# A change to a kernel

A Trainium2 kernel in Tile. Each change is traced through the code before it is run; then its result is given, and at the end why.

## The inputs

From the reference program:

~~~python
D_MODEL = 1024
BATCH = 1
SEQ = 2048
DEPTH = 1
DEC_BATCH = 1
DEC_SEQ = 32
PAST_LEN = 512
CHUNK = 64
D_MIX = D_MODEL
D_POOL = D_MIX // 2
D_HG = D_MIX - D_POOL
POOL_WINDOWS = (2, 4, 8, 16)
N_POOL_GROUPS = len(POOL_WINDOWS)
POOL_GROUP = D_POOL // N_POOL_GROUPS
POOL_HIST = max(POOL_WINDOWS) - 1
HG_HEAD_DIM = 128
HG_HEADS = D_HG // HG_HEAD_DIM
D_IN = D_POOL + 4 * D_HG
D_FF = -(-8 * D_MODEL // (3 * 256)) * 256
EPS = 1e-6
kernel_name = "hymba_pool_hgrn2_stream_step"
_drawn_inputs = setup_inputs
def setup_inputs(seed: int = 0) -> dict:
    key = jax.random.key(seed)
    ks = jax.random.split(key, 20)
    f32 = jnp.float32
    def nrm(k, shape, scale):
        return jax.random.normal(k, shape, f32) * scale
    return {
        "x_prompt": nrm(ks[0], (BATCH, SEQ, D_MODEL), 1.0),
        "x_sample": nrm(ks[1], (DEC_BATCH, DEC_SEQ, D_MODEL), 1.0),
        "cache_pool": nrm(ks[2], (DEPTH, DEC_BATCH, POOL_HIST, D_POOL), 1.0),
        "state_hgrn": nrm(ks[3], (DEPTH, DEC_BATCH, HG_HEADS, HG_HEAD_DIM, HG_HEAD_DIM), 0.5),
        "g_pre_mix": 1.0 + nrm(ks[4], (DEPTH, D_MODEL), 0.05),
        "w_in": nrm(ks[5], (DEPTH, D_MODEL, D_IN), D_MODEL ** -0.5),
        "w_pool": nrm(ks[6], (DEPTH, N_POOL_GROUPS, POOL_GROUP, POOL_GROUP), POOL_GROUP ** -0.5),
        "pool_scale": 1.0 + nrm(ks[7], (DEPTH, D_POOL), 0.05),
        "lb_logits": nrm(ks[8], (DEPTH + 1, D_HG), 0.5),
        "g_hg_norm": 1.0 + nrm(ks[9], (DEPTH, HG_HEAD_DIM), 0.05),
        "w_out": nrm(ks[10], (DEPTH, D_MIX, D_MODEL), D_MIX ** -0.5),
        "g_post_mix": 1.0 + nrm(ks[11], (DEPTH, D_MODEL), 0.05),
        "g_pre_ffn": 1.0 + nrm(ks[12], (DEPTH, D_MODEL), 0.05),
        "w_gate": nrm(ks[13], (DEPTH, D_MODEL, D_FF), D_MODEL ** -0.5),
        "w_up": nrm(ks[14], (DEPTH, D_MODEL, D_FF), D_MODEL ** -0.5),
        "w_down": nrm(ks[15], (DEPTH, D_FF, D_MODEL), D_FF ** -0.5),
        "g_post_ffn": 1.0 + nrm(ks[16], (DEPTH, D_MODEL), 0.05),
    }
def setup_inputs(seed=0):
    import zlib
    import numpy as np
    out = dict(_drawn_inputs(seed))
    spreads = {}
    factors = {}
    for name, (base, spread) in spreads.items():
        noise = np.random.default_rng([zlib.crc32(name.encode()), seed]).standard_normal(out[name].shape)
        drawn = base * np.exp(spread * noise) if base else spread * noise
        out[name] = __import__('jax').numpy.asarray(drawn.astype(out[name].dtype))
    for name, factor in factors.items():
        out[name] = (out[name] * factor).astype(out[name].dtype)
    return out
~~~

## The kernel

This version passes the check below. Parts that the changes do not touch are left out, as marked.

~~~python
from contextlib import ExitStack
import numpy as np
import concourse.bass as bass
import concourse.tile as tile
from concourse import mybir
F32 = mybir.dt.float32
F32R = mybir.dt.float32r
BF16 = mybir.dt.bfloat16
I32 = mybir.dt.int32
AF = mybir.ActivationFunctionType
ALU = mybir.AluOpType
PSUM = bass.MemoryType.PSUM
P = 128
D = 1024
KD = D // P
# ... lines 16 to 20 left out
NS = 32
# ... lines 22 to 24 left out
NU = 39
NT = 22
NSB = 4
STEP = 1900.0
LOOK = 1
LOOKRAW = 2
TMAX = HALF + NS
CHUNK = 128
NCH = HALF // CHUNK
C_ID = 0
C_MASK = P
NGRP = 6
C_RC = C_MASK + NGRP * 16
C_I4 = C_RC + 4 * 16
C_END = C_I4 + NS
# ... lines 40 to 46 stand in the diff
    s = np.arange(P) % 32
    t = np.arange(32)
    m = []
    ev, od = t[0::2], t[1::2]
    m.append(s[:, None] == ev[None, :])
    m.append((s[:, None] == od[None, :]) | (s[:, None] == od[None, :] - 1))
    for lev in (1, 2, 3, 4):
        h = 1 << lev
        tr = t[(t // h) % 2 == 1]
        m.append((s[:, None] // (2 * h) == tr[None, :] // (2 * h)) & ((s[:, None] // h) % 2 == 0))
    for i, mm in enumerate(m):
        c[:, C_MASK + 16 * i:C_MASK + 16 * (i + 1)] = mm.astype(np.float32)
    for g, w in enumerate(WINDOWS):
        c[:, C_RC + 16 * g:C_RC + 16 * (g + 1)] = 1.0 / np.minimum(np.arange(16) + 1, w).astype(np.float32)[None, :]
    c[:, C_I4:C_I4 + NS] = (s[:, None] == t[None, :]).astype(np.float32)
    return c
def body(tc, ins, outs, cst):
    nc = tc.nc
    ctx = ExitStack()
    with ctx:
# ... lines 67 to 69 left out
        SP = ctx.enter_context(tc.tile_pool(name="sp", bufs=2))
        MM = ctx.enter_context(tc.tile_pool(name="mm", bufs=4, space=PSUM))
# ... lines 72 to 75 left out
        def xtile(name, shape=None):
            return UP.tile(shape or [P, TMAX], F32R, tag="u", name=name)
        def mmbank(name="mmb"):
            return MM.tile([P, 512], F32, tag="mm", name=name)
        def axbank(name="axb"):
            return AX.tile([P, 512], F32, tag="ax", name=name)
        def small(name, shape, bufs=4, dt=F32):
            return SP.tile(shape, dt, tag=name, name=name, bufs=bufs)
        def t2(name, shape=None, dt=F32):
            return TP.tile(shape or [P, 512], dt, tag="t", name=name)
        cons = CP.tile([P, C_END], F32, name="cons")
        x_first = []
        rows = t2("rows", [32, P])
        nc.vector.memset(rows, 0.0)
        for i in range(2):
            xt = ztile("xt", [P, D])
            nc.sync.dma_start(out=xt, in_=ins["x_prompt"][0, i * P:(i + 1) * P, :])
            x_first.append((xt, P))
# ... lines 94 to 104 left out
        w_gate = ins["w_gate"][0]
        w_up = ins["w_up"][0]
        w_down = ins["w_down"][0]
        vec = CP.tile([P, 32], F32, name="vec")
        vps = axbank("vps")
        nc.tensor.transpose(vps[:, 0:32], rows, ident[0:32, 0:32])
        nc.vector.tensor_copy(vec, vps[:, 0:32])
        g_pre, g_ffn, p_scale, g_hg = vec[:, 0:8], vec[:, 8:16], vec[:, 16:20], vec[:, 28:29]
        lbt = CP.tile([P, 5, 4], F32, name="lbt")
        lb, oml = lbt[:, 3], lbt[:, 4]
        def gate_bounds():
            la, lz = vec[:, 20:24], vec[:, 24:28]
            nc.vector.tensor_tensor(lbt[:, 0], la, lz, ALU.max)
            nc.vector.tensor_tensor(lbt[:, 1], la, lbt[:, 0], ALU.subtract)
# ... lines 119 to 151 left out
        def mm(out, l, r, start, stop, ns, more=False):
            nc.tensor.matmul(out, l, r, start=start, stop=stop, skip_group_check=more)
            Pace.t += ns
        def rcost(n):
            return max(107.0, n / 2.4 + 2.5)
        class Task:
            def __init__(self, gen, delay=0.0, after=None):
                self.gen, self.ready, self.after, self.done = gen, Pace.t + delay, after, False
                Pace.tasks.append(self)
            def step(self):
                try:
                    self.ready = Pace.t + next(self.gen)
                except StopIteration:
                    self.done = True
                    Pace.tasks.remove(self)
            def finish(self):
                if self.after is not None and not self.after.done:
                    self.after.finish()
                while not self.done:
                    self.step()
# ... lines 172 to 177 left out
        def split(raw):
            hi, lo = [], []
# ... lines 180 to 187 left out
        def raw_cols(w, c0):
            raw = ztile("wraw", [P, KD * P])
            nc.sync.dma_start(out=raw.rearrange("p (k c) -> p k c", c=P), in_=w[:, c0:c0 + P].rearrange("(k p) c -> p k c", p=P))
            return raw
        def raw_rows2(w, k, c0):
            raw = ztile("wrow", [P, 2 * 512])
            nc.sync.dma_start(out=raw.rearrange("p (k c) -> p k c", c=512),
                              in_=w[k * P:(k + 2) * P, c0:c0 + 512].rearrange("(k p) c -> p k c", p=P))
            return raw
        def raw_down(j):
            raw = ztile("wdr", [P, D])
# ... lines 199 to 205 left out
        def want(fn):
            Stream.items.append(fn)
        def ahead(n):
            its = Stream.items
            while Stream.nraw < min(n + LOOKRAW, len(its)):
                its[Stream.nraw] = its[Stream.nraw]()
                Stream.nraw += 1
            while Stream.nsplit < min(n, len(its)):
# ... lines 214 to 223 left out
        def gemm_cols(w, act, n0, n1, ps):
            _, hi, lo = w
# ... lines 226 to 228 left out
            for k, (ah, al) in enumerate(act):
                wh, wl = (x[k // 4][:, (k % 4) * P:(k % 4 + 1) * P] for x in (hi, lo))
                for a, b in ((wh, ah), (wh, al), (wl, ah)):
                    mm(ps[:, 0:n], a, b[:, n0:n1], i == 0, i == cnt - 1, rcost(n))
                    i += 1
                poll()
        def sumsq(src, r, st):
            junk = SP.tile([P, D], BF16, tag="junk", name="junk", bufs=1)
            nc.scalar.activation(junk[0:r, 0:src.shape[1]], src, AF.Square, accum_out=st)
        def rstd_of(st, r, split2=False):
            if split2:
                nc.gpsimd.tensor_scalar(st[0:r, 2:3], st[0:r, 1:2], 1.0 / D, st[0:r, 2:3], ALU.mult, ALU.add)
            else:
                nc.gpsimd.tensor_scalar(st[0:r, 2:3], st[0:r, 0:1], 1.0 / D, EPS, ALU.mult, ALU.add)
# ... lines 243 to 247 left out
        def to_channels(tiles, dst, gcol, col0, seen=None, which=()):
            n = P * len(tiles)
            per = 512 // n
            for k0 in range(0, KD, per):
                ps = axbank("tps")
                for kk in range(per):
                    for i, xn in enumerate(tiles):
                        c = kk * n + i * P
                        nc.tensor.transpose(ps[:, c:c + P], xn[:, (k0 + kk) * P:(k0 + kk + 1) * P], ident)
                        tick(107)
                for kk in range(per):
                    k = k0 + kk
                    src = ps[:, kk * n:(kk + 1) * n]
                    hi, lo = dst[k]
                    nc.scalar.activation(hi[:, col0:col0 + n], src, AF.Copy, scale=gcol[:, k:k + 1])
                    nc.vector.scalar_tensor_tensor(lo[:, col0:col0 + n], src, gcol[:, k:k + 1],
                                                   hi[:, col0:col0 + n].bitcast(F32), ALU.mult, ALU.subtract)
                if seen is not None:
# ... lines 266 to 273 stand in the diff
                        c = kk * 256 + i * P
                        nc.tensor.transpose(ps[:, c:c + P], xn[:, (2 * kp + kk) * P:(2 * kp + kk + 1) * P], ident)
# ... lines 276 to 313 stand in the diff
            for k in range(KD):
                nc.tensor.transpose(ps[:, k * NS:(k + 1) * NS], xn[0:NS, k * P:(k + 1) * P], ident[0:NS, 0:NS])
                tick(60)
            nc.vector.tensor_tensor(raw, ps[:, 0:KD * NS].rearrange("p (k t) -> p k t", t=NS),
                                    gcol.unsqueeze(2).broadcast_to([P, KD, NS]), ALU.mult)
            for k in range(KD if dst else 0):
                hi, lo = dst[k]
                nc.scalar.copy(hi[:, HALF:TMAX], raw[:, k])
                nc.vector.tensor_tensor(lo[:, HALF:TMAX], raw[:, k], hi[:, HALF:TMAX].bitcast(F32), ALU.subtract)
        def sample_sum(dst, ps, nq):
            nc.scalar.copy(dst, ps[0:32, :])
            for q in range(1, nq):
                nc.vector.tensor_tensor(dst, ps[32 * q:32 * q + 32, :], dst, ALU.add)
        def sample_mm(ps, i, n, l, r):
            q = i % 4
            mm(ps[32 * q:32 * q + 32, :], l, r, i < 4, i >= n - 4, 215.0)
# ... lines 330 to 333 left out
        def make_half(B):
            S = Half()
            S.B = B
            S.T = TMAX if B else HALF
            S.tok0 = HALF if B else 0
            S.blocks = [(0, 352), (352, 704), (704, 1056)] if B else [(0, 512), (512, 1024)]
            return S
        def front_norm(S, tg):
            def channels():
                if S.hT is None:
                    S.hT = [(xtile(f"hThi{k}"), xtile(f"hTlo{k}")) for k in range(KD)]
                    if S.B:
                        S.hsr = SP.tile([P, KD, NS], F32, tag="hs", name="hsr", bufs=1)
                        S.ysr = SP.tile([P, KD, NS], F32, tag="ysr", name="ysr", bufs=1)
            early = not S.B and tg == 0
            xs = list(x_first) if early else []
            if early:
                ahead(0)
            for i in range(len(xs), 4):
                xt = ztile("xt", [P, D])
                r0 = S.tok0 + (tg * 4 + i) * P
                nc.sync.dma_start(out=xt, in_=x_p[r0:r0 + P, :])
                xs.append((xt, P))
            if S.B and tg == 1:
                xq = ztile("xts", [NS, D])
                nc.sync.dma_start(out=xq, in_=x_s)
                xs.append((xq, NS))
            yield 1000.0 if S.B else 0.0
            if early:
                channels()
                for a in (0, 2):
                    for xt, r in xs[a:a + 2]:
                        st = new_stat()
                        sumsq(xt, r, st[0:r, 0:1])
                        nc.vector.tensor_scalar(xt, xt, rstd_of(st, r), None, ALU.mult)
                    yield 2000.0
                    yield from to_channels([x for x, _ in xs[a:a + 2]], S.hT, g_pre, a * P, S.seen[tg], (a // 2,))
                return
            rs = []
            for xt, r in xs:
                st = new_stat()
                sumsq(xt, r, st[0:r, 0:1])
                rs.append(rstd_of(st, r))
            for (xt, r), q in zip(xs, rs):
                nc.vector.tensor_scalar(xt, xt, q, None, ALU.mult)
            xq = xs[4][0] if len(xs) > 4 else None
            xs = [x for x, _ in xs[:4]]
            yield 8000.0 if S.B else 6000.0
            channels()
            yield from to_channels(xs, S.hT, g_pre, tg * 512, S.seen[tg], (0, 1))
            if xq is not None:
# ... lines 385 to 398 left out
        def values(S, tg):
# ... lines 400 to 403 left out
            sps = axbank("vsps") if smp else None
            early = not S.B and tg == 0
# ... lines 406 to 409 left out
            for k, tiles in steps:
                if k not in ws:
                    ws[k] = take(1 if early else 2)
                raw, hi, lo = ws[k]
# ... lines 414 to 417 left out
                for kk in range(2):
                    ah, al = S.hT[k + kk]
                    cs = slice(kk * 512, kk * 512 + 512)
# ... lines 421 to 472 left out
        def put_y(S, k, cols, raw):
            hi, lo = S.y[k]
            nc.scalar.copy(hi[:, cols], raw)
            nc.vector.tensor_tensor(lo[:, cols], raw, hi[:, cols].bitcast(F32), ALU.subtract)
        def hgrn(S, H, h):
            B, T = S.B, S.T
# ... lines 479 to 487 left out
            def group(goff, src, pick, n=16):
                for c, j, out in blks:
                    c0 = c * P + 32 * j
# ... lines 491 to 494 left out
            def merge(m, tcur):
                nonlocal toff
                L = 1 << m
# ... lines 498 to 508 left out
            def masked(dst, bank, row0, col0, nch, r):
                bv = bank[row0:row0 + r, col0:col0 + 96 * nch].rearrange("p (c x) -> p c x", x=96)
                for i in range(NGRP):
                    mk = cons[row0:row0 + r, C_MASK + 16 * i:C_MASK + 16 * i + 16].bitcast(I32).unsqueeze(1).broadcast_to([r, nch, 16])
                    src = bv[:, :, 16 * i:16 * i + 16]
                    if i == 1 or i == 2:
                        src = bv[:, :, 16:48].rearrange("p c (b y) -> p c b y", y=4)[:, :, :, 2 * i - 2:2 * i]
# ... lines 516 to 522 left out
                    else:
                        L = 1 << (i - 1)
                        o = dst.rearrange("p c (a two l) -> p c a two l", two=2, l=L)[:, :, :, 1, :]
                        mk = mk.rearrange("p c (a l) -> p c a l", l=L)
                        src = src.rearrange("p c (a l) -> p c a l", l=L)
# ... lines 528 to 546 left out
            for c in range(NCH):
                o = 384 + (c % 4) * 32
                for j in (0, 2):
                    c0 = c * P + 32 * j
# ... lines 551 to 591 left out
            for sb in range(2):
                kps = axbank("kps")
                for c in range(4):
                    c0 = (sb * 4 + c) * P
# ... lines 596 to 635 left out
            if B:
# ... lines 637 to 649 left out
                s1 = small("S0", [P, P], bufs=2)
# ... lines 651 to 670 left out
        def pool_window(S, g, e_t, es):
# ... lines 672 to 690 left out
            else:
                nc.vector.tensor_copy(es[:, 0:HIST], shist[:, g, 0:HIST])
                s1, s2 = small("es1", [P, 48], bufs=2), small("es2", [P, 48], bufs=2)
                S.ds[g] = s2 if w in (2, 8) else s1
                window(es, NS, (s1, s2), S.ds[g], False)
        def pool_mix(S, g, e_t, es):
            S.y[g] = (ztile("yhi", dt=F32R), ztile("ylo", dt=F32R))
            d_t = S.d[g]
            for sbk in range(2):
                ps = axbank("pps")
                mm(ps, wpool[:, g, :], d_t[:, sbk * 512:(sbk + 1) * 512], True, True, 858.0)
                hi, lo = S.y[g]
# ... lines 703 to 720 left out
        def project(S, tg):
            tcB[0] = S.B
            smp = S.B and tg == 1
            yms = [ztile("ym", [P, D]) for _ in range(4)]
            yss = ztile("yms", [NS, D]) if smp else None
            sts = [new_stat() for _ in range(5 if smp else 4)]
            for dh in range(2):
                ds = slice(dh * 512, dh * 512 + 512)
                pss = [mmbank("ops") for _ in range(3)] + [axbank("ops")]
                sps = axbank("osps") if smp else None
                for ki in range(0, KD, 2):
                    k = KORDER[ki]
                    raw, hi, lo = take(2)
                    if k == 6:
                        S.hgrn.finish()
                    elif k == 2:
                        S.pools[2].finish()
                    elif k == 0:
                        S.pools[0].finish()
                    for kk in range(2):
                        ah, al = S.y[k + kk]
                        cs = slice(kk * 512, kk * 512 + 512)
                        for i in range(4):
                            ts = slice((tg * 4 + i) * P, (tg * 4 + i + 1) * P)
                            for n, (a, b) in enumerate(((ah, hi[kk]), (ah, lo[kk]), (al, hi[kk]))):
                                mm(pss[i], a[:, ts], b, ki + kk == 0 and n == 0, ki + kk == KD - 1 and n == 2, rcost(512))
                            poll()
                        if smp:
                            sample_mm(sps, ki + kk, KD, S.ysr[:, k + kk, :], raw[:, cs])
                if dh == 0 and tg == 1:
                    S.post[0].finish()
                for i in range(4):
                    nc.vector.tensor_tensor(yms[i][:, ds], pss[i], S.gpm[:, ds], ALU.mult)
                    sumsq(pss[i], P, sts[i][:, dh:dh + 1])
                if smp:
                    sample_sum(yss[:, ds], sps, 4)
                    sumsq(yss[:, ds], NS, sts[4][0:NS, dh:dh + 1])
                    nc.gpsimd.tensor_tensor(yss[:, ds], yss[:, ds], S.gpm[0:NS, ds], ALU.mult)
                if dh == 0:
                    for i in range(5 if smp else 4):
                        r = P if i < 4 else NS
                        nc.gpsimd.tensor_scalar(sts[i][0:r, 2:3], sts[i][0:r, 0:1], 1.0 / D, EPS, ALU.mult, ALU.add)
            S.post.append(Task(post(S, tg, yms, yss, sts), 0.0, after=S.post[-1] if S.post else None))
        def post(S, tg, yms, yss, sts):
            if tg == 0:
                S.F = {}
                if S.B:
                    S.hs2 = SP.tile([P, KD, NS], F32, tag="hs", name="hs2", bufs=1)
            its = []
            for i in range(5 if yss is not None else 4):
                ym, r = (yms[i], P) if i < 4 else (yss, NS)
                r0 = S.tok0 + (tg * 4 + i) * P if i < 4 else SEQ
                xsrc = x_p[r0:r0 + P, :] if i < 4 else x_s
                its.append((ym, r, r0, xsrc, sts[i], rstd_of(sts[i], r, True)))
            yield 600.0
            def stat2(ym, r):
                s2 = new_stat()
                sumsq(ym, r, s2[0:r, 0:1])
                return rstd_of(s2, r)
            def scaled(it, q, act):
# ... lines 781 to 783 left out
                else:
                    nc.vector.tensor_scalar(ym, ym, q, None, ALU.mult)
            def x_halves(r, xsrc):
                xh = [t2("xr") for _ in range(2)]
                for i in range(2):
                    nc.sync.dma_start(out=xh[i][0:r], in_=xsrc[:, i * 512:(i + 1) * 512])
                return xh
            q = [None] * len(its)
            for n, (ym, r, r0, xsrc, st, rs) in enumerate(its):
                xh = x_halves(r, xsrc)
                for i in range(2):
                    ds = slice(i * 512, (i + 1) * 512)
                    nc.vector.scalar_tensor_tensor(ym[:, ds], ym[:, ds], rs, xh[i][0:r], ALU.mult, ALU.add)
                nc.sync.dma_start(out=x1d[r0:r0 + r, :], in_=ym)
                if n >= 1:
                    q[n - 1] = stat2(*its[n - 1][:2])
                if n == 3:
                    scaled(its[0], q[0], False)
                yield 2100.0
            last = len(its) - 1
            q[last] = stat2(*its[last][:2])
# ... lines 805 to 827 stand in the diff
                    out += [(m - 1, 4), (m - 1, 3)]
                out += [(m, 6), (m, 2), (m, 7), (m, 5)]
            return out + [(n - 1, 4), (n - 1, 3)]
        def hidden(S, pair, blk):
# ... lines 832 to 850 stand in the diff
            yield 2500.0
            zps = axbank("zps")
            for c in range(4):
                mm(zps[:, c * NS:(c + 1) * NS], st[:, c * P:(c + 1) * P], cons[:, C_I4:C_I4 + NS], True, True, 215.0)
            sg = small("sgs", [P, 2 * NS], bufs=2)
            nc.scalar.activation(sg, zps[:, 0:2 * NS], AF.Silu)
            nc.vector.tensor_tensor(S.hsm[:, 2 * pair:2 * pair + 2, :].rearrange("p j t -> p (j t)"),
                                    zps[:, 2 * NS:4 * NS], sg, ALU.mult)
# ... lines 859 to 896 stand in the diff
                    wh, wl = wf[:, 0, kk * P:(kk + 1) * P], wf[:, 1, kk * P:(kk + 1) * P]
# ... lines 898 to 974 stand in the diff
                nc.sync.dma_start(out=xh[i][0:r], in_=x1d[row0:row0 + r, i * 512:(i + 1) * 512])
            return xh
        def finish(fs, r, row0, out, st):
            xh = residual(row0, r)
            rs = rstd_of(st, r, True)
            for i in range(2):
                ds = slice(i * 512, i * 512 + 512)
                nc.vector.scalar_tensor_tensor(fs[i][0:r], fs[i][0:r], rs, xh[i][0:r], ALU.mult, ALU.add)
                nc.sync.dma_start(out=out[:, ds], in_=fs[i][0:r])
        class Down:
            w = [None] * len(GROUPS)
        def down_load(g):
            W = Down.w[g] = Half()
            W.np = len(GROUPS[g])
            W.r = [(raw_down(2 * p), raw_down(2 * p + 1)) for p in GROUPS[g]]
            W.t1, W.t2, W.t3, W.f = [None] * W.np, [None] * W.np, [None] * W.np, {}
        def down_form(g, p):
            W = Down.w[g]
            hi, lo = xtile("dhi", [P, W.np * 512]), xtile("dlo", [P, W.np * 512])
            for i, (r1, r2) in enumerate(W.r):
                b11, b12, b21, b22 = r1[:, 0:512], r1[:, 512:1024], r2[:, 0:512], r2[:, 512:1024]
                if p == 6:
                    W.t1[i], W.t2[i] = t2("t1"), t2("t2")
                    nc.gpsimd.tensor_tensor(W.t1[i], b12, b11, ALU.subtract)
                    nc.gpsimd.tensor_tensor(W.t2[i], b22, W.t1[i], ALU.subtract)
                elif p == 7:
                    W.t3[i] = t2("t3")
                    nc.gpsimd.tensor_tensor(W.t3[i], b22, b12, ALU.subtract)
                elif p == 4:
                    nc.gpsimd.tensor_tensor(W.t2[i], b21, W.t2[i], ALU.subtract)
                src = {1: b11, 2: b21, 3: b22, 4: W.t2[i], 5: W.t1[i], 6: W.t2[i], 7: W.t3[i]}[p]
                cs = slice(i * 512, (i + 1) * 512)
                nc.scalar.copy(hi[:, cs], src)
                nc.vector.tensor_tensor(lo[:, cs], src, hi[:, cs].bitcast(F32), ALU.subtract)
            W.f[p] = (hi, lo)
# ... lines 1010 to 1014 left out
        def down(halves):
            units = [(g, S, tp) for g in range(len(GROUPS)) for S in halves for tp in range(4)]
            U = [Half() for _ in units]
            acc = {}
            sacc = [axbank("sacc") for _ in range(2)]
# ... lines 1020 to 1022 left out
            def fetch(n, p):
                if n < len(units):
                    g, S, tp = units[n]
                    W = Down.w[g]
                    tl = t2("hst", [P, len(GROUPS[g]), 2, P], F32R)
                    nc.sync.dma_start(out=tl.bitcast(F32), in_=S.hd[g][p - 1, tp])
                    U[n].h[p] = tl
            def product(n, p, ps, start):
                g = units[n][0]
                W, h = Down.w[g], U[n].h.pop(p)
                hi, lo = W.f[p]
                for i in range(W.np):
                    cs = slice(i * 512, (i + 1) * 512)
                    ah, al, wh, wl = h[:, i, 0, :], h[:, i, 1, :], hi[:, cs], lo[:, cs]
                    for k, (a, b) in enumerate(((ah, wh), (ah, wl), (al, wh))):
                        mm(ps, a, b, start and i == 0 and k == 0, i == W.np - 1 and k == 2, rcost(512), not start)
                    poll()
            def plus(n, dst, ps):
# ... lines 1041 to 1049 stand in the diff
                f = acc[t][:, dh * 512:dh * 512 + 512]
                if t not in stats:
                    stats[t] = [new_stat(), 0, {}]
                st, _, fs = stats[t]
                sumsq(f, P, st[:, dh:dh + 1])
                if dh == 0:
                    nc.gpsimd.tensor_scalar(st[:, 2:3], st[:, 0:1], 1.0 / D, EPS, ALU.mult, ALU.add)
                fg = fs[dh] = t2("fg")
                (nc.vector if n == len(units) - 1 else nc.gpsimd).tensor_tensor(fg, f, gpf[0][:, dh * 512:dh * 512 + 512], ALU.mult)
                stats[t][1] += 1
                if stats[t][1] == 2:
                    finish(fs, P, t * P, outs[0][0, t * P:(t + 1) * P, :], st)
            def step(n, p):
                g, S, tp = units[n]
                last = g == len(GROUPS) - 1
                u = U[n]
                t = (8 if S.B else 0) + tp
                if p == 1:
                    for q in (t, t + 4):
                        if q not in acc:
                            acc[q] = ztile("acc", [P, D])
                    u.x = mmbank("dx")
                    product(n, 1, u.x, True)
                    plus(n, acc[t][:, 0:512], u.x)
                elif p == 2:
                    z = mmbank("dz")
                    product(n, 2, z, True)
                    add(acc[t][:, 0:512], z)
                    if last:
                        half_done(n, t, 0)
                elif p == 6:
                    product(n, 6, u.x, False)
                    plus(n, acc[t + 4][:, 0:512], u.x)
                elif p == 7:
                    u.y = axbank("dy")
                    product(n, 7, u.y, True)
                elif p == 5:
                    product(n, 5, u.x, False)
                    plus(n, acc[t + 4][:, 512:1024], u.x)
                    add(acc[t + 4][:, 512:1024], u.y)
                    if last:
                        half_done(n, t + 4, 1)
                elif p == 4:
                    product(n, 4, u.y, False)
                    add(acc[t + 4][:, 0:512], u.y)
                    if last:
                        half_done(n, t + 4, 0)
                else:
                    product(n, 3, u.x, False)
                    if g == 0:
                        nc.scalar.copy(acc[t][:, 512:1024], u.x)
                    else:
                        add(acc[t][:, 512:1024], u.x)
                    if last:
                        half_done(n, t, 1)
            def sample(g):
                W = Down.w[g]
# ... lines 1107 to 1111 left out
            def sample_out():
                facc = ztile("facc", [NS, D])
                st = new_stat()
                fs = []
                for dh in range(2):
                    ds = slice(dh * 512, dh * 512 + 512)
                    sample_sum(facc[:, ds], sacc[dh], 4)
                    sumsq(facc[:, ds], NS, st[0:NS, dh:dh + 1])
                    if dh == 0:
                        nc.gpsimd.tensor_scalar(st[0:NS, 2:3], st[0:NS, 0:1], 1.0 / D, EPS, ALU.mult, ALU.add)
# ... lines 1122 to 1149 left out
        for S in halves:
# ... lines 1151 to 1160 left out
        with tc.manual_schedule(engines={mybir.EngineType.PE}):
# ... lines 1162 to 1205 left out
~~~

## The check

Each version is built for the chip and then run in the instruction-level simulator with its race detector on. The run must end, and the outputs must be finite and agree with the reference within bounds. A version can fail by a data race, a semaphore race, a deadlock, NaN or inf, wrong values, a read of memory that it has not written, or a refusal by the build. The simulator fills memory that was never written with NaN and refuses most reads of bytes that still belong to an earlier tile. Tile gives a tile its slot at its first write; tiles of one tag take their slots in the order in which the code first writes them, while other ready work may be reordered; a deadlock over slots is found when the kernel is built.

## Change 1, to the kernel above

~~~diff
--- before.py
+++ after.py
@@ -40,7 +40,8 @@
 NPAIR = NJ // 2
 GROUPS = [[0]] + [[p, p + 1] for p in range(1, NPAIR, 2)]
 PRODUCTS = (1, 2, 3, 4, 5, 6, 7)
-PREP = 6
+PREP = 4
+LEAD = 6
 def shape_constants():
     c = np.zeros((P, C_END), np.float32)
     c[:, C_ID:C_ID + P] = np.eye(P, dtype=np.float32)
@@ -266,8 +267,8 @@
                     for i in which:
                         seen[i] = k0 + per
                 yield (700.0 if seen is None and tcB[0] else 400.0) * per
-        def to_raw(tiles, raws, gcol, c0):
-            for kp in range(4):
+        def to_raw(tiles, raws, gcol, c0, minus=None):
+            for kp in (0, 2, 1, 3):
                 ps = axbank("tps")
                 for kk in range(2):
                     for i, xn in enumerate(tiles):
@@ -276,38 +277,47 @@
                         tick(107)
                 for kk in range(2):
                     k = 2 * kp + kk
-                    src, dst = ps[:, kk * 256:kk * 256 + 256], raws[kp][:, kk * 512 + c0:kk * 512 + c0 + 256]
-                    if kk == 0:
+                    cs = slice(kk * 512 + c0, kk * 512 + c0 + 256)
+                    src, dst = ps[:, kk * 256:kk * 256 + 256], raws[kp][:, cs]
+                    if kp < 2 and minus is not None:
+                        nc.vector.scalar_tensor_tensor(dst, src, gcol[:, k:k + 1], minus[kp][:, cs], ALU.mult, ALU.subtract)
+                    elif kp >= 2 if minus is not None else kk == 0:
                         nc.scalar.activation(dst, src, AF.Copy, scale=gcol[:, k:k + 1])
                     else:
                         nc.vector.tensor_scalar(dst, src, gcol[:, k:k + 1], None, ALU.mult)
                 yield 800.0
         def form(src):
-            hl = []
-            for r in src:
-                hi, lo = xtile("fhi", [P, D]), xtile("flo", [P, D])
+            hl = [(xtile("fhi", [P, D]), xtile("flo", [P, D])) for _ in src]
+            for r, (hi, lo) in zip(src, hl):
                 nc.scalar.copy(hi, r)
+            for r, (hi, lo) in zip(src, hl):
                 nc.vector.tensor_tensor(lo, r, hi.bitcast(F32), ALU.subtract)
-                hl.append((hi, lo))
             return hl
-        def sums(dst, a, b, op, engines):
-            for d, x, y, eng in zip(dst, a, b, engines):
-                eng.tensor_tensor(d, x, y, op)
+        def sums(dst, a, b, op):
+            for d, x, y in zip(dst, a, b):
+                nc.vector.tensor_tensor(d, x, y, op)
         def first_forms(S, raws):
             S.b11, S.b21 = raws[0:2], raws[2:4]
-            S.F[1], S.F[2] = form(S.b11), form(S.b21)
+            S.F[1] = form(S.b11)
+            yield 2000.0
+            S.F[2] = form(S.b21)
         def last_forms(S, raws):
-            b12, b22 = raws[0:2], raws[2:4]
-            v, g = nc.vector, nc.gpsimd
+            t1, b22 = raws[0:2], raws[2:4]
             t2s = [ztile("t2s", [P, D]) for _ in range(2)]
-            sums(S.b11, b12, S.b11, ALU.subtract, (v, g))
-            sums(t2s, b22, S.b11, ALU.subtract, (v, g))
+            sums(t2s, b22, t1, ALU.subtract)
+            yield 1000.0
             S.F[6] = form(t2s)
-            sums(b12, b22, b12, ALU.subtract, (g, g))
-            S.F[7] = form(b12)
-            S.F[5] = form(S.b11)
-            sums(S.b21, S.b21, t2s, ALU.subtract, (g, g))
+            yield 2000.0
+            sums(S.b11, t2s, S.b11, ALU.subtract)
+            yield 2000.0
+            S.F[7] = form(S.b11)
+            yield 2500.0
+            S.F[5] = form(t1)
+            yield 2500.0
+            sums(S.b21, S.b21, t2s, ALU.subtract)
+            yield 2500.0
             S.F[4] = form(S.b21)
+            yield 2500.0
             S.F[3] = form(b22)
         def sample_to_channels(xn, dst, gcol, raw):
             ps = axbank("stps")
@@ -805,23 +815,29 @@
             scaled(its[1], q[1], True)
             yield 500.0 if S.B else 1200.0
             raws = [ztile(f"h2raw{kp}", [P, D]) for kp in range(4)]
-            yield from to_raw(yms[0:2], raws, g_ffn, 0)
+            minus = S.b11 if tg else None
+            yield from to_raw(yms[0:2], raws, g_ffn, 0, minus)
             scaled(its[2], q[2], False)
             scaled(its[3], q[3], True)
             if last == 4:
                 scaled(its[4], q[4], False)
             yield 500.0 if S.B else 1500.0
-            yield from to_raw(yms[2:4], raws, g_ffn, 256)
-            (first_forms if tg == 0 else last_forms)(S, raws)
+            yield from to_raw(yms[2:4], raws, g_ffn, 256, minus)
             if last == 4:
                 sample_to_channels(yss, None, g_ffn, S.hs2)
+            yield 300.0
+            yield from (first_forms if tg == 0 else last_forms)(S, raws)
         def order_of(n, lead):
             out = []
             for a in range(0, lead, 2):
                 out += [(a, 1), (a + 1, 1), (a, 2), (a + 1, 2)]
             if lead:
-                out += [(0, 6), (0, 7), (1, 6), (0, 5), (1, 7), (0, 4), (0, 3), (1, 5), (2, 6), (1, 4), (1, 3), (2, 7),
-                        (3, 6), (2, 5), (3, 7), (2, 4), (2, 3), (3, 5)]
+                out += [(0, 6), (1, 6), (0, 7), (0, 5), (1, 7), (1, 5), (0, 4), (0, 3)]
+                for m in range(2, lead):
+                    if m % 2 == 0:
+                        out += [(m, 6), (m - 1, 4), (m - 1, 3), (m, 7)]
+                    else:
+                        out += [(m, 6), (m - 1, 5), (m, 7), (m - 1, 4), (m - 1, 3), (m, 5)]
             for m in range(lead, n):
                 out.append((m, 1))
                 if m:
@@ -832,19 +848,33 @@
             a11, a21, a12, a22 = blk
             g = next(i for i, grp in enumerate(GROUPS) if pair in grp)
             pi = GROUPS[g].index(pair)
+            blk.clear()
             s1, s2, s3 = (t2("hs") for _ in range(3))
-            nc.gpsimd.tensor_tensor(s1, a21, a22, ALU.add)
-            nc.gpsimd.tensor_tensor(s2, s1, a11, ALU.subtract)
-            nc.gpsimd.tensor_tensor(s3, a11, a21, ALU.subtract)
-            for p, src in ((1, a11), (2, a12), (4, a22), (6, s2), (5, s1), (7, s3), (3, s2)):
-                if p == 3:
-                    nc.gpsimd.tensor_tensor(s2, a12, s2, ALU.subtract)
-                hi, lo = t2("hhi", dt=F32R), t2("hlo", dt=F32R)
-                nc.scalar.copy(hi, src)
-                nc.vector.tensor_tensor(lo, src, hi.bitcast(F32), ALU.subtract)
+            v = nc.vector
+            v.tensor_tensor(s1, a21, a22, ALU.add)
+            v.tensor_tensor(s2, s1, a11, ALU.subtract)
+            src = {1: a11, 2: a12, 4: a22, 5: s1, 6: s2, 7: s3}
+            del blk, a22, s1
+            yield
+            for p in (1, 7, 4, 6, 2, 5, 3):
+                if p == 7:
+                    v.tensor_tensor(s3, a11, a21, ALU.subtract)
+                    del a11, a21, s3
+                if p == 5:
+                    v.tensor_tensor(s2, a12, s2, ALU.subtract)
+                    src[3] = s2
+                    del a12, s2
+                hi = t2("hhi", dt=F32R)
+                nc.scalar.copy(hi, src[p])
+                yield
+                lo = t2("hlo", dt=F32R)
+                v.tensor_tensor(lo, src.pop(p), hi.bitcast(F32), ALU.subtract)
                 for i, tl in enumerate((hi, lo)):
                     nc.sync.dma_start(out=S.hd[g][p - 1, :, :, pi, i, :].rearrange("t p c -> p t c"),
                                       in_=tl.bitcast(F32).rearrange("p (t c) -> p t c", c=P))
+                del hi, lo, tl
+                if p != 3:
+                    yield
         def sample_hidden(S, pair, sps):
             st = t2("sT")
             nc.vector.tensor_copy(st, sps)
@@ -859,38 +889,64 @@
         def gate_up(S, on_last):
             mats = [Half() for _ in range(2 * NPAIR)]
             for m, M in enumerate(mats):
-                M.w, M.r = (w_up if m % 2 else w_gate), [None, None]
-            slots = order_of(len(mats), 4)
+                M.w, M.r, M.f, M.held = (w_up if m % 2 else w_gate), [None, None], {}, m < 4 or m >= LEAD
+                M.early, M.formed, M.sampled = None, set(), not S.B
+            slots = order_of(len(mats), LEAD)
             S.hd = [DP.tile([7, 4, P, len(grp), 2, P], F32, name=f"hd{S.B}{g}") for g, grp in enumerate(GROUPS)]
             if S.B:
                 S.hsm = ztile("hsm", [P, NJ, NS])
-            def load(m, i):
-                if m < len(mats) and mats[m].r[i] is None:
-                    mats[m].r[i] = raw_cols(mats[m].w, (m // 2 * 2 + i) * P)
-            def prep(m, p):
+            jobs, later = [], []
+            def load(m, p):
                 M = mats[m]
-                load(m, 0)
-                if p not in (1, 2):
-                    load(m, 1)
+                if m < LEAD and p == 1:
+                    M.early = raw_cols(M.w, m // 2 * 2 * P)
+                elif p == (6 if m < LEAD else 1):
+                    M.r[0] = raw_cols(M.w, m // 2 * 2 * P)
+                if p == 6:
+                    M.r[1] = raw_cols(M.w, (m // 2 * 2 + 1) * P)
+            def prep_sum(m, p):
+                M = mats[m]
                 r1, r2 = M.r
                 if p == 6:
                     M.s1, M.s2 = t2("s1"), t2("s2")
-                    nc.gpsimd.tensor_tensor(M.s1, r2[:, 0:512], r2[:, 512:1024], ALU.add)
-                    nc.gpsimd.tensor_tensor(M.s2, M.s1, r1[:, 0:512], ALU.subtract)
+                    nc.vector.tensor_tensor(M.s1, r2[:, 0:512], r2[:, 512:1024], ALU.add)
+                    nc.vector.tensor_tensor(M.s2, M.s1, r1[:, 0:512], ALU.subtract)
                 elif p == 7:
                     M.s3 = t2("s3")
-                    nc.gpsimd.tensor_tensor(M.s3, r1[:, 0:512], r2[:, 0:512], ALU.subtract)
+                    nc.vector.tensor_tensor(M.s3, r1[:, 0:512], r2[:, 0:512], ALU.subtract)
                 elif p == 3:
-                    nc.gpsimd.tensor_tensor(M.s2, r1[:, 512:1024], M.s2, ALU.subtract)
-                src = {1: lambda: r1[:, 0:512], 2: lambda: r1[:, 512:1024], 4: lambda: r2[:, 512:1024],
-                       5: lambda: M.s1, 6: lambda: M.s2, 7: lambda: M.s3, 3: lambda: M.s2}[p]()
-                wf = xtile("wf", [P, 2, 512])
-                nc.scalar.copy(wf[:, 0], src)
-                nc.vector.tensor_tensor(wf[:, 1], src, wf[:, 0].bitcast(F32), ALU.subtract)
-                M.f[p] = wf
-                if m >= 3 and p in (6, 7):
-                    load(m + 1, p - 6)
+                    nc.vector.tensor_tensor(M.s2, r1[:, 512:1024], M.s2, ALU.subtract)
+                    M.formed.add(0)
+                    del r1, r2
+                    drop(M)
+            def drop(M):
+                for i in M.formed if M.sampled else ():
+                    M.r[i] = None
+            def source(M, p):
+                if p in (1, 2):
+                    r = M.r[0] if M.early is None else M.early
+                    return r[:, (p - 1) * 512:p * 512]
+                return M.r[1][:, 512:1024] if p == 4 else {5: "s1", 6: "s2", 7: "s3", 3: "s2"}[p]
+            def prep_hi(m, p):
+                M = mats[m]
+                wf = M.f[p] = xtile("wf", [P, 2, 512])
+                src = source(M, p)
+                nc.scalar.copy(wf[:, 0], getattr(M, src) if isinstance(src, str) else src)
+            def prep_lo(m, p):
+                M = mats[m]
+                wf, src = M.f[p], source(M, p)
+                nc.vector.tensor_tensor(wf[:, 1], getattr(M, src) if isinstance(src, str) else src,
+                                        wf[:, 0].bitcast(F32), ALU.subtract)
+                if isinstance(src, str) and p != 6:
+                    delattr(M, src)
+                if p == 2:
+                    M.early = None
+                if p == 4:
+                    M.formed.add(1)
+                    drop(M)
             def product(M, p, ps, start):
+                while p not in S.F:
+                    S.post[1].step()
                 wf, F = M.f.pop(p), S.F[p]
                 for kk in range(4):
                     bh, bl = (x[:, (kk % 2) * 512:(kk % 2) * 512 + 512] for x in F[kk // 2])
@@ -898,77 +954,126 @@
                     for n, (a, b) in enumerate(((wh, bh), (wh, bl), (wl, bh))):
                         mm(ps, a, b, start and kk == 0 and n == 0, kk == 3 and n == 2, rcost(512), not start)
                     poll()
-            def close(M, c):
+            def close(M, name):
+                c = getattr(M, name)
                 if M.gate is None:
-                    nc.scalar.activation(c, c, AF.Silu)
-            def times(M, c, name):
-                if M.gate is not None:
+                    later.append(lambda: nc.scalar.activation(c, c, AF.Silu))
+                else:
                     nc.vector.tensor_tensor(c, c, getattr(M.gate, name), ALU.mult)
+            def sampled(m, M):
+                if not S.B:
+                    return
+                S.post[1].finish()
+                sps = M.sps = axbank("gsps") if m % 2 == 0 else mats[m - 1].sps
+                for i in range(2):
+                    c0 = (m % 2) * 256 + i * P
+                    for k in range(KD):
+                        q = k % 4
+                        mm(sps[32 * q:32 * q + 32, c0:c0 + P], S.hs2[:, k, :], M.r[i][:, k * P:(k + 1) * P],
+                           k < 4, k >= 4, 31.0)
+                M.sampled = True
+                drop(M)
+                if m % 2:
+                    Task(sample_hidden(S, m // 2, sps))
             def step(m, p):
                 M = mats[m]
                 if p == 1:
                     M.gate = mats[m - 1] if m % 2 else None
-                    M.x = mmbank("gx")
+                    M.x = mmbank("gx") if M.held else axbank("gw")
                     product(M, 1, M.x, True)
                     M.c11 = t2("c11")
                     nc.scalar.copy(M.c11, M.x)
+                    if not M.held:
+                        M.p1, M.c11 = M.c11, t2("c11")
                 elif p == 2:
-                    z = axbank("gz")
-                    product(M, 2, z, True)
-                    nc.vector.tensor_tensor(M.c11, z, M.c11, ALU.add)
-                    close(M, M.c11)
-                    times(M, M.c11, "c11")
+                    if M.held:
+                        z = axbank("gz")
+                        product(M, 2, z, True)
+                        nc.vector.tensor_tensor(M.c11, z, M.c11, ALU.add)
+                        close(M, "c11")
+                    else:
+                        product(M, 2, M.x, False)
+                        if M.gate is None:
+                            nc.scalar.activation(M.c11, M.x, AF.Silu)
+                        else:
+                            nc.vector.tensor_tensor(M.c11, M.x, M.gate.c11, ALU.mult)
                 elif p == 6:
-                    product(M, 6, M.x, False)
+                    if not M.held:
+                        M.x = mmbank("gx")
+                    product(M, 6, M.x, not M.held)
                     M.c21 = t2("c21")
-                    nc.scalar.copy(M.c21, M.x)
-                    if S.B:
-                        sps = M.sps = axbank("gsps") if m % 2 == 0 else mats[m - 1].sps
-                        load(m, 1)
-                        for i in range(2):
-                            c0 = (m % 2) * 256 + i * P
-                            for k in range(KD):
-                                q = k % 4
-                                mm(sps[32 * q:32 * q + 32, c0:c0 + P], S.hs2[:, k, :], M.r[i][:, k * P:(k + 1) * P],
-                                   k < 4, k >= 4, 56.0)
-                        if m % 2:
-                            Task(sample_hidden(S, m // 2, sps))
+                    if M.held:
+                        nc.scalar.copy(M.c21, M.x)
+                    else:
+                        nc.vector.tensor_tensor(M.c21, M.x, M.p1, ALU.add)
+                    sampled(m, M)
                 elif p == 7:
                     M.y = axbank("gy")
                     product(M, 7, M.y, True)
                 elif p == 5:
                     product(M, 5, M.x, False)
                     M.c22 = t2("c22")
-                    nc.scalar.copy(M.c22, M.x)
-                    nc.vector.tensor_tensor(M.c22, M.y, M.c22, ALU.add)
-                    close(M, M.c22)
-                    times(M, M.c22, "c22")
+                    if M.held:
+                        nc.scalar.copy(M.c22, M.x)
+                    else:
+                        nc.vector.tensor_tensor(M.c22, M.x, M.p1, ALU.add)
+                    def rest():
+                        nc.vector.tensor_tensor(M.c22, M.y, M.c22, ALU.add)
+                        close(M, "c22")
+                    later.append(rest)
                 elif p == 4:
                     product(M, 4, M.y, False)
                     nc.vector.tensor_tensor(M.c21, M.y, M.c21, ALU.add)
-                    close(M, M.c21)
-                    times(M, M.c21, "c21")
+                    close(M, "c21")
                 else:
                     product(M, 3, M.x, False)
                     M.c12 = t2("c12")
+                    src = M.x
+                    if not M.held:
+                        src = M.c12
+                        nc.vector.tensor_tensor(M.c12, M.x, M.p1, ALU.add)
+                        M.p1 = None
                     if M.gate is None:
-                        nc.scalar.activation(M.c12, M.x, AF.Silu)
+                        nc.scalar.activation(M.c12, src, AF.Silu)
                     else:
-                        nc.vector.tensor_tensor(M.c12, M.x, M.gate.c12, ALU.mult)
-                        hidden(S, m // 2, (M.c11, M.c12, M.c21, M.c22))
-            for M in mats:
-                M.f = {}
-            done = 0
+                        nc.vector.tensor_tensor(M.c12, src, M.gate.c12, ALU.mult)
+                        jobs.append(hidden(S, m // 2, [M.c11, M.c12, M.c21, M.c22]))
+                        mats[m - 1] = mats[m] = None
+            def job():
+                if jobs and next(jobs[0], 0) == 0:
+                    jobs.pop(0)
+            nl = ns = nh = nlo = 0
+            def advance(n):
+                nonlocal nl, ns, nh, nlo
+                while nl < min(n + PREP + 6, len(slots)):
+                    load(*slots[nl])
+                    nl += 1
+                while ns < min(n + PREP + 3, len(slots)):
+                    prep_sum(*slots[ns])
+                    ns += 1
+                while nh < min(n + PREP + 2, len(slots)):
+                    prep_hi(*slots[nh])
+                    nh += 1
+                while nlo < min(n + PREP + 1, len(slots)):
+                    prep_lo(*slots[nlo])
+                    nlo += 1
             S.post[0].finish()
             for n, (m, p) in enumerate(slots):
-                if n == 8:
-                    S.post[1].finish()
-                while done < min(n + PREP + 1, len(slots)):
-                    prep(*slots[done])
-                    done += 1
-                    if done == len(slots):
-                        on_last()
+                advance(n)
+                for fn in later[:]:
+                    later.remove(fn)
+                    fn()
+                job()
+                if len(jobs) > 1:
+                    job()
+                if n == len(slots) - 6:
+                    on_last()
                 step(m, p)
+            for fn in later:
+                fn()
+            later.clear()
+            while jobs:
+                job()
         def residual(row0, r):
             xh = [t2("x1r") for _ in range(2)]
             for i in range(2):
@@ -1041,9 +1146,7 @@
                 if units[n][0] == 0:
                     nc.scalar.copy(dst, ps)
                 else:
-                    e = t2("pe")
-                    nc.scalar.copy(e, ps)
-                    nc.gpsimd.tensor_tensor(dst, dst, e, ALU.add)
+                    add(dst, ps)
             def add(dst, ps):
                 nc.vector.tensor_tensor(dst, ps, dst, ALU.add)
             def half_done(n, t, dh):
~~~

### Trace

1. The diff, hunk by hunk.
- Constants: `PREP` 6 to 4, new `LEAD = 6`.
- `to_raw`: order (0, 2, 1, 3), optional `minus`; banks of `ax`.
- `form`, `sums`, `first_forms`, `last_forms`: generators, sums on VectorE, new algebra.
- `post`: passes `minus = S.b11`, moves `sample_to_channels` ahead of the forms.
- `order_of`: new lead section.
- `hidden`: generator; tag `t`.
- `gate_up`: `load`, `prep_sum`, `prep_hi`, `prep_lo`, `M.early`, `M.held`; tags `u`, `t`, z tiles.
- `step`: unheld path for m = 4, 5 (`axbank("gw")`, `M.p1`), `later`, `jobs`; tags `mm`, `ax`.
- `plus`: VectorE add straight from PSUM.

2. Algebra of the forms. Old values: t1 = b12 − b11, t2s = b22 − t1, F7 = b22 − b12, F5 = t1, F4 = b21 − t2s, F3 = b22. New: for tg = 1, kp 0 and 1 write `src*gcol − minus[kp]` = b12 − b11 with the same `cs`, so `raws[0:2]` is t1. `t2s − S.b11` = b22 − b12 + b11 − b11 = b22 − b12, which matches F7. `S.b11` is overwritten after `to_raw` and `form(S.b11)` have read it in program order. `elif kp >= 2 if minus is not None else kk == 0` parses as a conditional expression, and kp 2 and 3 take the scaled copy. The `scalar_tensor_tensor` has one PSUM tensor input, as the Trainium skill's "PSUM — Partial Sum Buffer" requires of VectorE. All seven forms keep their values.

3. `order_of(22, 6)`, taking NJ = 22 from D_FF = 2816.
- 0–11: (0,1)(1,1)(0,2)(1,2)(2,1)(3,1)(2,2)(3,2)(4,1)(5,1)(4,2)(5,2)
- 12–19: (0,6)(1,6)(0,7)(0,5)(1,7)(1,5)(0,4)(0,3)
- 20–23: (2,6)(1,4)(1,3)(2,7)
- 24–29: (3,6)(2,5)(3,7)(2,4)(2,3)(3,5)
- 30–33: (4,6)(3,4)(3,3)(4,7)
- 34–39: (5,6)(4,5)(5,7)(4,4)(4,3)(5,5)
- 40–46: (6,1)(5,4)(5,3)(6,6)(6,2)(6,7)(6,5)

Every (m, p) appears once. Each gate product precedes the up product of the same number.

4. Does an up step read a gate tile before the deferred Silu? `later` runs at the start of the next slot. Tightest case is c22: (0,5) at slot 15 queues `rest`; at 16 it adds `M.y` and queues Silu; at 17 Silu runs; (1,5) at 17 queues its `rest`, which multiplies at 18. In the steady part (m,5) is followed by (m+1,1), (m,4), so `rest` reads `M.y` one slot before product 4 accumulates into it. In the lead part the gaps are 15→18, 17→21, 25→27, 29→31, 35→37, 39→41, all at least two slots. c21 of a gate gets Silu the slot after (m,4), long before (m+1,4). `rest` holds `M` itself, so `mats[m] = None` leaves it intact.

5. Unheld path, m = 4. Product 1 starts `gw` and is copied into `M.p1`. Product 2 accumulates without start, giving P1 + P2, and `c11` is its Silu. No other start lands in that bank, since it belongs to this live tile. At p = 6 a new `gx` starts with `start=True`, so c21 = P6 + P1, c22 = P6 + P5 + P1 (+ P7), c12 = P6 + P5 + P3 + P1. These equal the held values.

6. Banks of `mm` (4). Slots 0, 1, 4, 5 take all four. They are freed at (0,3) = 19, (1,3) = 22, (2,3) = 28, (3,3) = 32. New requests come at (4,6) = 30, (5,6) = 34 and (6,1) = 40, each with a bank free. For `ax`: two `gw` are live together over slots 9–10. In half B `gsps` lives from (0,6) to the task after (1,6). The pool line for `AX` is left out; `MM` takes four of the eight banks, leaving at most four. At slot 16 `gy0`, `gy1`, `gsps` and `zps` make four, and `zps` does not depend on a later product. Tight, with no cycle shown.

7. Weights. Loads run 10 slots ahead, sums 7, hi 6, lo 5. For m < 6, `M.early` is loaded at (m,1) and cleared in `prep_lo(m,2)`; `r[0]` and `r[1]` are loaded at (m,6) before `prep_sum(m,6)`. For m ≥ 6, `r[0]` loads at (m,1). Could `drop` clear `r[0]` before `source` needs it? In half A it is cleared in `prep_sum(m,3)`, and (m,2) lies at least four slots before (m,3) while the sum leads lo by two, so `prep_lo(m,2)` comes first. `r[1]` is cleared in `prep_lo(m,4)`, after the sums for 6 and 7. In half B `M.sampled` gates the clearing until the sample matmuls are traced.

8. Does `prep_sum(m,3)` overwrite `M.s2` before `prep_lo(m,6)` reads it? It runs at slot i3 − 6, and `prep_lo(m,6)` at i6 − 4. That needs i3 − i6 > 2; the gaps are 7, 9, 8, 8, 8, 8 and 6 in the steady part, and 5 for the last matrix. `M.s1` is read by the sum at 6 and removed at `prep_lo(m,5)`.

9. `product` steps `S.post[1]` until `S.F[p]` exists. The forms appear in order 6, 7, 5, 4, 3. F[3] is set by the `step` that also ends the generator, after which the loop condition is false. In half B `sampled` finishes `post[1]` at slot 12, and `S.hs2` is written earlier in that generator. A repeated `finish()` returns on `done`.

10. `hidden`. `blk.clear()` follows the unpacking. For p = 7, s3 is written before `src[7]`, the same tile, is read. p = 6 reads s2, hi then lo, before p = 5 overwrites it with `a12 − s2`, which becomes `src[3]`. Each `del` names a bound local once, and `hi, lo, tl` are rebound every trip. Yields give None and exhaustion gives 0, so `job` pops correctly: 14 yields plus the end make 15 calls against 14 slots per pair, which the second `job()` absorbs. The last `rest` of (21,5) runs at the next slot, before (21,3) queues the job.

11. `on_last` now fires at `len − 6`. The old code fired when `done` reached the end, at n = len − 7, so it is one slot later. Its body is left out. If it fetches `S.hd`, the order against the last job matters; in the old code the last `hidden` also followed `on_last`, and here `while jobs` drains before `gate_up` returns. Slices written by pair 10 could not have been read there before either.

12. Slot pressure on `u`, `t` and z tiles. Live `wf` tiles are about six ahead, against seven before. Tag `t` holds six `c11` plus two `p1` after slot 11, more than before, with the sums formed 7 slots ahead. In half B the raw weights load 10 slots ahead and stay until sampled. The pool lines are left out (`NT = 22` suggests the `t` count), so no total can be formed. Within `hidden`, s3 is written after one `hhi`/`hlo` pair, and each first write follows releases traced earlier.

13. `plus` becomes `tensor_tensor(dst, ps, dst)`: one PSUM input, dst written in group 0 by the copy. The same sum results.

14. Weighing. The algebra, slot order, deferred calls and names all close on printed lines, and Tile places the semaphores. The riskiest new access is `rest` reading `M.y` before product 4; the `later` loop ahead of `step(m, p)` closes it. The remaining risk is a slot deadlock on `t`, `ax` or z tiles, whose sizes are not printed. The forecast is a pass.

Verdict before the run: it passes the check (chance of passing: 66 in 100).

### Result

The version passed the check.

## Why change 1 passed

A near version deadlocked:

~~~text
DeadlockException: Deadlock detected!
Tile gx_4222 (needed by I-4223, InstMatmult from kernel.py::154) is waiting for a slot of tag 'mm' of pool 'mm' (bufs=4); all of that tag's slots are held by gx_3936, gx_3969, gx_4068, gx_4103.
If the tiles on a line above must be live at the same time, raise bufs= for their tag or give some of them another tag.
  line 1305, in kernel: nc, arrays = build(inputs)
  line 1300, in build: with tile.TileContext(nc) as tc:
~~~

From that version to this one:

~~~diff
--- before.py
+++ after.py
@@ -980,5 +980,5 @@
                 if p == 1:
                     M.gate = mats[m - 1] if m % 2 else None
-                    M.x = mmbank("gx")
+                    M.x = mmbank("gx") if M.held else axbank("gw")
                     product(M, 1, M.x, True)
                     M.c11 = t2("c11")
@@ -1073,5 +1073,6 @@
                 fn()
             later.clear()
-            return jobs
+            while jobs:
+                job()
         def residual(row0, r):
             xh = [t2("x1r") for _ in range(2)]
~~~

The tightest resource is tag `mm`, four slots by `tc.tile_pool(name="mm", bufs=4, space=PSUM)`. The deciding rule comes from that line and the message: a tile holds its slot until its last use, so five live `gx` tiles cannot be built.

With `LEAD = 6`, `order_of` runs products 1 and 2 of matrices 0 to 5 before any product 6. A held `M.x` keeps accumulating through products 6, 5 and 3, so matrices 0 to 3 fill all four slots until (0,3) at slot 19.

The near version wrote `M.x = mmbank("gx")` for every matrix. At (4,1), slot 8, it asked for a fifth bank, while (0,3) stands later in PE order. The message shows `gx_4222` waiting on `gx_3936`, `gx_3969`, `gx_4068`, `gx_4103`, likely matrix 4 behind matrices 0 to 3. Tile found this while building, so no program resulted.

The line `M.x = mmbank("gx") if M.held else axbank("gw")` keeps it right. `M.held` is `m < 4 or m >= LEAD`, so matrices 4 and 5 use `ax` and keep P1 in `M.p1`. They take `gx` only at (4,6), slot 30, and (5,6), slot 34, when one earlier bank is live at each point. The kernel before the change passed a lead of 4, which matched the four slots.

On a chip. No chip run of this version is shown, and a pass in the simulator leaves that open.

The trace in hindsight. The forecast was right. Steps 5 and 6 decided it: four `gx` banks at slots 0, 1, 4, 5, with m = 4, 5 on `gw`.

Step 6: "`gy0`, `gy1`, `gsps` and `zps` make four" is false; `sample_hidden` reads `sps` only in `nc.vector.tensor_copy(st, sps)`, ahead of the line that makes `zps`, so `gsps` need not be live beside `zps` and the count is too high.

Step 7: "Loads run 10 slots ahead, sums 7, hi 6, lo 5" is one too high throughout, as are the 7 and the 10 in step 12; the bounds in `advance` are exclusive, so the leads are 9, 6, 5 and 4, as step 8 counts them.

Step 4: "Tightest case is c22" is false; `c11` is tighter, since the Silu queued at (0,2), slot 2, runs at the start of slot 3, just before (1,2) multiplies by it. The order still holds.

Steps 6, 11 and 12 rested on left-out lines; the pass settles those slot doubts for the build.

To carry over. When a change lengthens the lead of a software pipeline, count the PSUM accumulators that stay open from first product to last read against `bufs` of their tag. Any beyond that number must be evacuated early or placed under another tag, unless `bufs` is raised or the lead shortened.
